# A change to a kernel

A Trainium2 kernel in raw Bass. Each change is traced through the code before it is run; then its result is given, and at the end why.

## The inputs

From the reference program:

~~~python
D_MODEL = 1024
BATCH = 1
SEQ = 256
DEPTH = 2
N_META = 16
GRID_W = 64
Q_BLOCK = 128
HEAD_DIM = 64
A_HEADS = D_MODEL // 256
A_VDIM = 2 * HEAD_DIM
B_HEADS = D_MODEL // 128
B_KV_HEADS = 2
C_HEADS = D_MODEL // 64
C_KV_HEADS = 2
WINDOW = 128
D_FF = 4 * D_MODEL
REL_BUCKETS = 32
REL_MAX_DIST = 128
REL_HEADS = A_HEADS + C_HEADS
ROPE_THETA = 10000.0
ROPE_AXIS_DIM = HEAD_DIM // 2
EPS = 1e-6
NEG_INF = -1e30
N_EVEN = (DEPTH + 1) // 2
N_ODD = DEPTH // 2
A_Q = A_HEADS * 2 * HEAD_DIM
A_K = A_HEADS * 2 * HEAD_DIM
A_V = A_HEADS * A_VDIM
B_Q = B_HEADS * HEAD_DIM
B_K = B_KV_HEADS * HEAD_DIM
B_V = B_KV_HEADS * HEAD_DIM
EVEN_SPLITS = (A_Q, A_Q + A_K, A_Q + A_K + A_V, A_Q + A_K + A_V + B_Q, A_Q + A_K + A_V + B_Q + B_K)
EVEN_IN = A_Q + A_K + A_V + B_Q + B_K + B_V
EVEN_MIX = A_HEADS * A_VDIM + B_HEADS * HEAD_DIM
C_Q = C_HEADS * HEAD_DIM
C_K = C_KV_HEADS * HEAD_DIM
ODD_SPLITS = (C_Q, C_Q + C_K)
ODD_IN = C_Q + 2 * C_K
ODD_MIX = C_HEADS * HEAD_DIM
def setup_inputs(seed=0):
    out = dict(first_inputs(seed))
    for name, value in second_inputs(seed + 1).items():
        if name != "x":
            out[name + "_2"] = value
    return out
def setup_inputs(seed=0):
    import zlib
    import numpy as np
    out = dict(_drawn_inputs(seed))
    spreads = {}
    factors = {'qk_norm': 2.93,
     'sinks': 8.0,
     'kv_norm_2': 4.58,
     'attn_norm_2': 8.0,
     'router_group_b_2': 6.098,
     'router_expert_b_2': 8.0}
    for name, (base, spread) in spreads.items():
        noise = np.random.default_rng([zlib.crc32(name.encode()), seed]).standard_normal(out[name].shape)
        drawn = base * np.exp(spread * noise) if base else spread * noise
        out[name] = __import__('jax').numpy.asarray(drawn.astype(out[name].dtype))
    for name, factor in factors.items():
        out[name] = (out[name] * factor).astype(out[name].dtype)
    return out
~~~

## The kernel

This version passes the check below. Parts that the changes do not touch are left out, as marked.

~~~python
import math
from contextlib import ExitStack
import numpy as np
import concourse.bass as bass
from concourse import mybir
F32 = mybir.dt.float32
F32R = mybir.dt.float32r
I32 = mybir.dt.int32
BF16 = mybir.dt.bfloat16
ALU = mybir.AluOpType
ACT = mybir.ActivationFunctionType
AX = mybir.AxisListType
P = 128
D = 1024
KC = D // P
META, REAL = 16, 256
T0 = META + REAL
EPS = 1e-6
SLOTS = 6
DENSE_SLOTS = 4
AHEAD = 3
TILE = 4096
DH = 64
A_HEADS, C_HEADS = 4, 16
BUCKETS = 32
# ... lines 26 to 38 left out
CONST = {}
# ... lines 40 to 46 left out
    CONST[_name] = (_at, _at + _w)
# ... lines 48 to 60 left out
def constants():
# ... lines 62 to 86 left out
    pos = i.astype(f)
# ... lines 88 to 113 left out
    first, room = np.zeros(EXPERTS, f), np.zeros(EXPERTS, f)
# ... lines 115 to 131 left out
    onehot = (bucket[None, :] == np.arange(BUCKETS)[:, None]).astype(f)
    return c, onehot[:, ::-1]
def program(nc, A, out, dbg=None):
    ctx = ExitStack()
    def sb(name, shape, dt=F32):
        return ctx.enter_context(nc.sbuf_tensor(name, shape, dt))
    def sem(name):
        return ctx.enter_context(nc.semaphore(name))
# ... lines 140 to 142 left out
        before = {}
# ... lines 144 to 151 left out
        assert key not in uses, key
# ... lines 153 to 156 left out
    quarters, quarter_of, read, segment_end = [], {}, [], {}
# ... lines 158 to 402 left out
    def plan_moe(l):
# ... lines 404 to 414 left out
        uses["moe", l, "entry"] = dict(before={e: max(n for f, n in last_on if f == e) for e in
# ... lines 416 to 495 left out
    for key in LOADS:
# ... lines 497 to 505 left out
        if key == ("ret_out", 3) or key == ("wo", 1):
            l = 0 if key[0] == "ret_out" else 1
            uses["moe", l, "tiles"] = list(holder)
            holder = [("moe", l)] * DENSE_SLOTS
            recent = [0, 3, 1, 2]
    PLAIN = {("kv", 2 + j): ("mv", j, 1) for j in range(2)}
    def tile_free(key):
        if key in PLAIN:
            return psum_full, uses[PLAIN[key]]["full"]
        return wl_ready, 1 + max(c for (name, j, q), c in quarter_of.items() if (name, j) == key)
    with nc.sbuf_tensor("ring", [P, SLOTS, TILE], F32) as ring:
        pass
# ... lines 518 to 523 stand in the diff
    xn = sb("xn", [P, KC, T0])
    SW = T0 + 1
    with nc.sbuf_tensor("ret_low", [P, 2 * KC, REAL], F32R) as yl:
        pass
    with nc.sbuf_tensor("ahead_a", [P, TILE], F32) as ahead_a:
        pass
    xh = sb("x_high", [P, KC, T0], F32R)
    with nc.sbuf_tensor("x_low", [P, KC, T0], F32R) as xl:
        pass
# ... lines 533 to 536 left out
    MLP_AT, GATE_AT = C_HEADS * TW + 2 * 4 * T0, 8192
    with nc.sbuf_tensor("before_hidden", [P, MLP_AT], F32):
        with nc.sbuf_tensor("hidden_high", [P, 2, 4, T0], F32R) as hh, \
             nc.sbuf_tensor("hidden_low", [P, 2, 4, T0], F32R) as hl:
            pass
    with nc.sbuf_tensor("before_gate", [P, GATE_AT], F32):
        with nc.sbuf_tensor("ret_high", [P, 2 * KC, REAL], F32R) as yh:
            pass
    EXPERT_AT = ARENA - 2048 - REAL
    RANK_AT = 6768
    AHEAD_AT = RANK_AT + 144
    with nc.sbuf_tensor("before_experts", [P, EXPERT_AT], F32):
        with nc.sbuf_tensor("results_high", [P, D], F32R) as yeh, \
             nc.sbuf_tensor("results_low", [P, D], F32R) as yel, \
             nc.sbuf_tensor("slot_token", [P, REAL], F32R) as oht:
# ... lines 552 to 557 stand in the diff
    small = sb("small", [P, 448])
    def const(name, *dims):
        a = cst[:, CONST[name][0]:CONST[name][1]]
        return a.rearrange("p (a b) -> p a b", a=dims[0]) if dims else a
    def expert_slot(s):
        return {6: ahead_a[:, :], 7: ahead_b}[s] if s >= SLOTS else ring[:, s, :]
    def slot(s, k=8):
        return expert_slot(s).rearrange("p (k n) -> p k n", k=k)
    pos = [0]
    def area(n, *dims, at=None):
        a = pos[0] if at is None else at
        if at is None:
            pos[0] += n
        assert a + n <= ARENA, (a, n)
        v = arena[:, a:a + n]
        if len(dims) == 2:
            v = v.rearrange("p (a b) -> p a b", a=dims[0])
        if len(dims) == 3:
            v = v.rearrange("p (a b c) -> p a b c", a=dims[0], b=dims[1])
        if len(dims) == 4:
            v = v.rearrange("p (a b c d) -> p a b c d", a=dims[0], b=dims[1], c=dims[2])
        return v
    spos = [0]
    def tiny(n, *dims):
        a = spos[0]
        spos[0] += n
        assert spos[0] <= 448
# ... lines 585 to 590 left out
    pos[0] = 0
# ... lines 592 to 602 left out
    spare = cst[:, CONST["decay"][0]:CONST["decay"][0] + 8 * T0].rearrange("p (a b) -> p a b", a=8)
    vT, head_rms, sub_sq, sub_rms = spare[:, 0:2, :], spare[:, 2:7, :], spare[:, 0:4, :], spare[:, 4:8, :]
    onehot = pT[0:BUCKETS, 0, 0, :, :].rearrange("p a b -> p (a b)")
    onehot_table = pT[0:BUCKETS, 0, 1, 0, 0:A_HEADS + C_HEADS]
    pos[0] = 0
# ... lines 608 to 611 left out
    S1 = cst[:, CONST["decay"][0]:CONST["decay"][0] + 6 * SW].rearrange("p (u m w) -> p u m w", u=3, m=2)
    kcraw, vcraw = S1[:, 2, 0, 0:T0], S1[:, 2, 1, 0:T0]
    bias_m = cst[:, CONST["decay"][0] + 6 * SW:CONST["decay"][0] + 6 * SW + C_HEADS * 2 * (META + 1)].rearrange(
        "p (h t w) -> p h t w", h=C_HEADS, t=2)
    assert CONST["decay"][0] + 8 * SW <= CONST["causal"][1]
    pT1 = area(2 * 2 * 3 * REAL, 2, 2, 3, REAL)
    pos[0] = C_HEADS * TW
    relu = area(4 * T0, 4, T0)
    hid = area(4 * T0, 4, T0)
    pos[0] = 0
# ... lines 622 to 625 left out
    assert pos[0] == GATE_AT + 16 * REAL
# ... lines 627 to 630 left out
    pos[0] = 0
    mq = area(8 * REAL, 8, REAL)
    mk = area(8 * REAL, 8, REAL)
    mv = area(2 * D, 2, D)
# ... lines 635 to 639 left out
    pos[0] = 0
    xnat = area(2 * D, 2, D)
    xn_flat = xn[:, :, :].rearrange("p a b -> p (a b)")
    xe = xn_flat[:, 0:8 * P].rearrange("p (a b) -> p a b", a=8)
    rowp = xn_flat[:, 8 * P:8 * P + 2 * REAL].rearrange("p (a b) -> p a b", a=2)
    eq = xn_flat[:, 8 * P + 2 * REAL:8 * P + 3 * REAL]
# ... lines 646 to 651 stand in the diff
    dg = area(4 * P, 2, 2, P)
    raw2 = area(8 * REAL, 8, REAL, at=0)
    lg = area(40, 2, 20)
    order = area(160, 10, 4, 4)
    rowsum, colsum = area(40, 10, 4), area(40, 10, 4)
    picks = area(80, 2, 10, 4)
    g4 = [area(8, 2, 4) for _ in range(2)]
# ... lines 659 to 693 left out
    assert pos[0] <= RANK_AT and AHEAD_AT + TILE <= EXPERT_AT, pos[0]
# ... lines 695 to 712 left out
    psum = ctx.enter_context(nc.psum_tensor("psum", [P, 8, 512], F32))
# ... lines 714 to 717 left out
    psum_full, act_drained, dve_drained = sem("psum_full"), sem("act_drained"), sem("dve_drained")
    folded = sem("folded")
    sum_full, sum_drained, r_ready = sem("sum_full"), sem("sum_drained"), sem("r_ready")
    drained = {"act": act_drained, "dve": dve_drained, "sum": sum_drained}
    pool_squared, gate_scaled, both_summed = sem("pool_squared"), sem("gate_scaled"), sem("both_summed")
    w_full = [sem(f"w_full{s}") for s in range(DENSE_SLOTS)]
    x_loaded, const_loaded, small_loaded = sem("x_loaded"), sem("const_loaded"), sem("small_loaded")
    oneh_loaded, tables_loaded, gains_loaded = sem("oneh_loaded"), sem("tables_loaded"), sem("gains_loaded")
    relrow_ready, relrow_saved, bias_a_loaded, bias_c_loaded = (sem("relrow_ready"), sem("relrow_saved"),
                                                               sem("bias_a_loaded"), sem("bias_c_loaded"))
    sq_ready, xn_ready, h_normed = sem("sq_ready"), sem("xn_ready"), sem("h_normed")
    dve_chain, act_chain = sem("dve_chain"), sem("act_chain")
    late_loaded, x_squared = sem("late_loaded"), sem("x_squared")
    headsq_ready, qk_normed, rope_done = sem("headsq_ready"), sem("qk_normed"), sem("rope_done")
    lam_exp, lam_prod, eps_set, zero_col = sem("lam_exp"), sem("lam_prod"), sem("eps_set"), sem("zero_col")
    max_ready, exp_done, probs_ready = sem("max_ready"), sem("exp_done"), sem("probs_ready")
    bias_masked, meta_saved, least = sem("bias_masked"), sem("meta_saved"), sem("least")
    subsq_ready, sub_done = sem("subsq_ready"), sem("sub_done")
    hid_ready, hh_ready, hl_ready = sem("hid_ready"), sem("hh_ready"), sem("hl_ready")
    wh_ready, wl_ready = sem("wh_ready"), sem("wl_ready")
    xh_ready, xl_ready = sem("xh_ready"), sem("xl_ready")
    ret_rot, ret_sT, ret_osq, ret_y = sem("ret_rot"), sem("ret_sT"), sem("ret_osq"), sem("ret_y")
# ... lines 740 to 745 stand in the diff
    moe = [dict((n, sem(f"moe{l}_{n}")) for n in
                ("pe", "onehot", "xe_act", "xe_dve", "oht", "silu", "hidden", "turned", "y_high", "y_low", "zeroed",
                 "chain", "half"))
           for l in range(2)]
    moe_w = [[sem(f"moe{l}_w{s}") for s in range(SLOTS + 2)] for l in range(2)]
    out_ready, out_saved = sem("out_ready"), sem("out_saved")
# ... lines 752 to 802 left out
    def _(sp):
        def load(key, pairs=None):
            t = tile[key]
            if t["after"] is not None:
                if t["after"][0] == "moe":
                    sp.wait_ge(moe[t["after"][1]]["pe"], pairs * 6 + pe_read[t["slot"] % 3])
                else:
                    sp.wait_ge(*tile_free(t["after"]))
            sp.dma_start(ring[:, t["slot"], :], A["w_dense"][t["n"], :, :]).then_inc(w_full[t["slot"]], 16)
        late = CONST["decay"][0]
# ... lines 813 to 828 left out
        def load_experts(l):
            dense = uses["moe", l, "tiles"]
# ... lines 831 to 843 left out
            def load_rest(p, load):
                for w in (1, 2):
                    sp.wait_ge(moe[l]["pe"], p * 6 + pe_read[w])
# ... lines 847 to 851 left out
            for p in range(1, EXPERTS // 2 - 1):
                if p < EXPERTS // 2 - 2:
                    n = p + 1 - FIXED // 2
                    e = [sp.value_load(expert_i[0:1, i:i + 1], min_val=FIXED, max_val=EXPERTS - 1) for i in (5 + n, 4 - n)]
                    sp.wait_ge(moe[l]["pe"], p * 6 + pe_read[0])
# ... lines 857 to 863 left out
            with sp.Fori(EXPERTS // 2 - 1, pairs) as p:
                e = [sp.value_load(expert_i[0:1, bass.ds(p * 2 + (x - FIXED), 1)], min_val=0, max_val=EXPERTS - 1)
                     for x in range(2)]
                for w in range(3):
                    sp.wait_ge(moe[l]["pe"], p * 6 + pe_read[w])
# ... lines 869 to 879 left out
        for key in LOADS:
            if key == ("in0", IN0[1]):
                sp.dma_start(onehot_table, A["rel_table"][:, :]).then_inc(oneh_loaded, 16)
                sp.dma_start(onehot[:, 0:NREL], A["onehot"][:, :]).then_inc(oneh_loaded, 16)
# ... lines 884 to 898 left out
    def _(pool):
# ... lines 900 to 907 left out
        def squares(l):
            m = MLP[l]
            cols = slice(0, m["T"])
# ... lines 911 to 914 left out
            def square(b, n, first=False):
# ... lines 916 to 918 left out
                pieces = slice(per * n, per * (n + 1))
# ... lines 920 to 928 left out
        def fold(i):
            c0, T, _, _ = NORMS[i]
            for x in range(2 if i == 5 else 1):
                part = squares2 if x else xn[:, :, c0:c0 + T]
                pool.wait_ge(sq_ready, sq_base[i] + 8 * x + 1)
                for c in range(1, KC):
# ... lines 935 to 937 left out
                    pool.tensor_tensor(part[:, 0, :], part[:, 0, :], part[:, c, :], ALU.add).then_inc(folded, 1)
# ... lines 939 to 945 left out
        for t in range(2):
            at = query_column(META + P * t)
            pool.tensor_copy(bias_m[:, :, t, 1:META + 1], keys_of(bias_c, at)[:, :, 0:META])
            ins = pool.tensor_scalar(bias_m[:, :, t, 0:1], sinks.unsqueeze(2), 8.0, None, ALU.mult)
        ins.then_inc(meta_saved, 1)
# ... lines 951 to 956 left out
        fold(2)
        fold(3)
        squares(1)
        fold(5)
        for l, last in enumerate((("ret_out", 7), ("wo", 3))):
            pool.wait_ge(psum_full, uses[last]["full"])
# ... lines 963 to 968 stand in the diff
    def _(pe):
        def take(key):
            for e, n in uses[key]["before"].items():
                pe.wait_ge(drained[e], n)
            return psum[:, uses[key]["banks"][0], :] if len(uses[key].get("banks", [0])) == 1 else None
# ... lines 974 to 986 left out
        def columns(key, high, low, T, split=None, idle=0):
# ... lines 988 to 991 left out
            for c in range(per):
                pe.wait_ge(wl_ready, c0 + c + 1)
                for k in range(KC):
                    if split is not None and c == 0:
                        pe.wait_ge(xl_ready, split_base[split] + (k + 1))
                    mm = three(o[:, c * T:(c + 1) * T], c0 + c, k, slice(k * P, (k + 1) * P), high[:, k, :],
# ... lines 998 to 1043 left out
        def scores0(s):
# ... lines 1045 to 1054 left out
            for m in range(2):
                mm = pe.matmul(psum[0:b - a, 2 * (s % 2) + m, 0:T0], q[64 * m:64 * m + 64, a:b],
                               k[64 * m:64 * m + 64, 0:T0], start=True, stop=True)
            mm.then_inc(psum_full, 1)
        def turn0(s):
# ... lines 1060 to 1063 left out
            for m in range(1 if j < 4 else 2):
                for kt, (ka, kb) in enumerate(KT):
                    mm = pe.transpose(psum[0:kb - ka, 4 + m, kt * P:kt * P + b - a], S0[0:b - a, s % 3, m, ka:kb],
# ... lines 1067 to 1086 left out
        def half_product(key, chunks, first, last):
            o = take(key) if first else psum[:, uses[key]["banks"][0], :]
            c0 = uses[key]["quarter"]
            pe.wait_ge(wl_ready, c0 + 1)
            for k in chunks:
                i = k - 4 if k >= 4 else k + 4
                pe.wait_ge(xl_ready, split_base["att0"] + i + 1)
                w = slice(2 * P * (k % 4) + P * (key[1] % 2), 2 * P * (k % 4) + P * (key[1] % 2) + P)
# ... lines 1095 to 1099 left out
        for key, a, b in (("relrow_a", 0, 512), ("relrow_b", 512, NREL)):
            o = take(key)
            pe.matmul(o[0:A_HEADS + C_HEADS, 0:b - a], onehot_table, onehot[:, a:b], start=True,
# ... lines 1103 to 1299 left out
        for j in range(4):
            take(("ret_v", j))
            b0, c0 = uses["ret_v", j]["banks"][0], uses["ret_v", j]["quarter"]
            for q in range(4):
                pe.wait_ge(wl_ready, c0 + q + 1)
                for half in range(2):
                    k = 2 * q + half
                    w = slice(512 * half, 512 * half + 512)
                    for tt in range(2):
                        o, t = psum[:, b0 + tt, :], slice(META + tt * P, META + (tt + 1) * P)
# ... lines 1310 to 1325 left out
        for h in range(RET_H + 1):
            if h < RET_H:
# ... lines 1328 to 1330 left out
                for c in range(4):
                    o = psum[:, b0 + c // 2, REAL * (c % 2):REAL * (c % 2) + REAL]
# ... lines 1333 to 1343 left out
        def router_scores(l, chunks):
            o = psum[:, uses["logit", l]["banks"][0], :]
            for c in chunks:
                pe.wait_ge(raw_squared, 4 * l + c // 2 + 1)
                pe.wait_ge(raw_ready, 8 * l + c + 1)
                for tt in range(2):
                    t = slice(META + tt * P, META + (tt + 1) * P)
                    pe.matmul(o[:, 40 + tt:41 + tt], raw2[:, c, tt * P:(tt + 1) * P], const("ones")[:, 0:1],
                              start=(c == 0 and tt == 0), stop=(c == KC - 1), skip_group_check=True)
                    mm = pe.matmul(o[:, 20 * tt:20 * tt + 20], xn[:, c, t], rw[l][:, c, :], start=False,
                                   stop=(c == KC - 1), skip_group_check=True)
            return mm
        for n in range(8):
# ... lines 1357 to 1362 left out
            half = slice(8 * (n // 4), 8 * (n // 4) + 8)
            o = take(("ret_out", n))
            c0 = uses["ret_out", n]["quarter"]
            for c in range(2):
                pe.wait_ge(wl_ready, c0 + c + 1)
                for k in range(KC):
                    if n % 4 == 0 and c == 0 and k % 4 == 0:
                        pe.wait_ge(xl_ready, split_base["ret"] + 8 * (n // 4) + k + 4)
                    mm = three(o[:, c * REAL:(c + 1) * REAL], c0 + c, k, slice(k * P, (k + 1) * P), yh[:, half, :][:, k, :],
# ... lines 1372 to 1375 left out
        def experts(l):
            M = moe[l]
            router_scores(l, range(4 if l else 6, KC)).then_inc(psum_full, 1)
            for n in range(4):
                o = take(("nat", l, n))
                tt, fh = n // 2, n % 2
                for c in range(4):
                    mm = pe.transpose(o[:, c * P:(c + 1) * P], xn[:, 4 * fh + c, META + tt * P:META + (tt + 1) * P],
# ... lines 1384 to 1394 left out
            def scatter(done):
                for c in range(KC):
                    for high, part in enumerate((yel, yeh)):
                        mm = pe.matmul(psum[:, 4 + c // 2, REAL * (c % 2):REAL * (c % 2) + REAL],
                                       part[:, c * P:(c + 1) * P], oht[:, :], start=False, stop=done and high == 1,
                                       skip_group_check=True)
                    if done and c % 2:
                        mm.then_inc(psum_full, 1)
                return mm
# ... lines 1404 to 1411 stand in the diff
            def both(w, bank, x_, k, cols, start, stop, wide):
                n = P - WIDE if wide else HALF
                for a in range(0, P, n):
                    mm = pe.matmul(psum[a:a + n, bank, :], x_[:, k, a:a + n], w[a >= (WIDE if wide else HALF)][:, k, cols],
                                   start=start, stop=stop)
                return mm
            got(("nat", l, 3))
            pe.wait_ge(M["zeroed"], 1)
            for b in range(4):
                pe.matmul(psum[:, 4 + b, :], yeh[:, 0:P], yeh[:, 0:512], start=True, stop=True).then_inc(M["pe"], 1)
            take(("gather", l))
            keep_busy(psum[:, 0, :], 4)
            pe.wait_ge(M["onehot"], 1)
            gather(True)
            def late_routing():
# ... lines 1427 to 1432 left out
                for tt in range(2):
                    for kk in range(2):
                        mm = pe.matmul(o[:, 0:PAIRS], mdoh[:, 2 * tt + kk, :], cw[:, 2 * tt + kk, :],
                                       start=(tt + kk == 0), stop=(tt + kk == 2))
                mm.then_inc(psum_full, 1)
            def pair(p, gates, gate_loads, wide=False, first=False):
# ... lines 1439 to 1442 left out
                for g in range(2):
# ... lines 1444 to 1447 left out
                    for k in range(KC):
                        mm = both(w, g, xe, k, slice(0, 512), k == 0, k == KC - 1, wide)
# ... lines 1450 to 1454 left out
                scatter(False).then_inc(M["pe"], 1)
                pe.wait_ge(M["hidden"], p + 1)
                if first:
                    got(("rows", l))
                    got(("slotw", l))
                for f in range(4):
# ... lines 1461 to 1466 stand in the diff
                    pe.wait_ge(moe_w[l][3 * x + 2], p * 16 + 16)
                for f in range(4):
                    for half in range(2):
                        mm = both([slot(2, 4), slot(5, 4)], 2 + half, hmid, f, slice(512 * half, 512 * half + 512),
                                  f == 0, f == 3, wide)
                mm.then_inc(M["pe"], 1)
# ... lines 1473 to 1483 left out
            keep_busy(psum[:, 0, :], 5)
# ... lines 1485 to 1500 left out
        def values2(j, tt):
            rows(("mv", j, tt), weights(("kv", 2 + j)), 0, 512, xn, META + tt * P, META + (tt + 1) * P)
        def half_product2(key, chunks):
# ... lines 1504 to 1506 left out
            for k in chunks:
                pe.wait_ge(xl_ready, split_base["moba"] + k + 1)
                for c in range(2):
                    w = slice(2 * P * (k % 4) + P * c, 2 * P * (k % 4) + P * c + P)
# ... lines 1511 to 1517 left out
        for tt in range(2):
            values2(0, tt)
# ... lines 1520 to 1565 left out
    def _(act):
        chain = [0]
        def link(ins):
            chain[0] += 1
            ins.then_inc(act_chain, 1)
            act.wait_ge(act_chain, chain[0])
        def full(key):
            act.wait_ge(psum_full, uses[key]["full"])
            b = uses[key]["banks"]
            return psum[:, b[0], :] if len(b) == 1 else psum[:, b[0]:b[0] + 2, :]
        def drain(key, dst, src, func=ACT.Copy, **kw):
# ... lines 1577 to 1582 left out
        def split_weights(upto, last_down=None):
            while done[0] < min(upto, segment_end[segment[0]]):
# ... lines 1585 to 1590 left out
                if c == segment_end[0]:
                    act.wait_ge(moe[0]["pe"], last_down)
                act.activation(split_view(wh, (name, j), c), quarter_view((name, j), q), ACT.Copy).then_inc(wh_ready, 1)
# ... lines 1594 to 1596 left out
        def split_input(name, pieces, src, dst, ready):
            for c in range(pieces):
# ... lines 1599 to 1601 left out
                act.activation(dst[:, c, :], src[:, c, :], ACT.Copy).then_inc(xh_ready, 1)
        def norm(i):
# ... lines 1604 to 1609 left out
            act.activation(rms[:, 0, 0:T], o[:, 0:T], ACT.Sqrt, bias=eps[:, 0:1], scale=1.0 / D).then_inc(act_drained, 1)
# ... lines 1611 to 1626 left out
        def root(i):
            _, T, _, _ = NORMS[i]
            act.wait_ge(sum_full, SUMS[i])
            o = psum[:, uses["norm", i]["banks"][0], :]
            act.activation(rms[:, 0, 0:T], o[:, 0:T], ACT.Sqrt, bias=eps[:, 0:1], scale=1.0 / D).then_inc(sum_drained, 1)
# ... lines 1632 to 1635 left out
        for c in range(KC):
            act.activation(xh[:, c, :], hT[:, c, :], ACT.Copy, scale=gain[:, c:c + 1]).then_inc(xh_ready, 1)
        split_weights(1)
        drain(("norm", 0), rms[:, 0, :], lambda o: o[:, 0:T0], ACT.Sqrt, bias=eps[:, 0:1], scale=1.0 / D)
# ... lines 1640 to 1646 left out
        def values_turned(j):
# ... lines 1648 to 1650 left out
            act.activation(dst[0:META, 2, :], o[0:META, 2 * P:3 * P], ACT.Copy).then_inc(act_drained, 1)
# ... lines 1652 to 1668 left out
        def exponentials(s):
# ... lines 1670 to 1678 left out
            for m in range(2):
                ins = act.activation(S0[0:n, s % 3, m, :], src[0:n, m, 0:T0], ACT.Exp, bias=nm[0:n, s % 2, m:m + 1],
                                     scale=0.125 if j >= 4 else -1.0, accum_out=rsum[0:n, s % 2, m:m + 1])
            ins.then_inc(exp_done, 1)
# ... lines 1683 to 1685 left out
        def turned0(s):
# ... lines 1687 to 1694 left out
            act.activation(pT[0:META, j % 2, 2, 0:M, a:b], o[0:META, 0:M, 2 * P:2 * P + b - a],
                           ACT.Copy).then_inc(act_drained, 1)
# ... lines 1697 to 1701 left out
        for s in range(N0 + 5):
# ... lines 1703 to 1721 left out
            for h in HIGH0.get(s, ()):
                act.wait_ge(sub_done, h + 1)
                act.activation(xh[:, h, :], xn[:, h, :], ACT.Copy).then_inc(xh_ready, 1)
# ... lines 1725 to 1729 left out
        act.activation(xh[:, 3, :], xn[:, 3, :], ACT.Copy).then_inc(xh_ready, 1)
        for n in range(8):
            stay_ahead(("ob", n))
        def mlp(l):
# ... lines 1734 to 1738 left out
            def split(x, i):
# ... lines 1740 to 1742 left out
                act.activation(split_view(wh, key, m["quarter"] + x), quarter_view(key, x % 4),
                               ACT.Copy).then_inc(wh_ready, 1)
            def relu_piece(b, q, parity, first=False):
# ... lines 1746 to 1752 left out
                act.activation(relu[:, pieces * n:pieces * (n + 1), 0:T],
                               psum[:, bk, 0:pieces * T].rearrange("p (c t) -> p c t", c=pieces),
                               ACT.Relu).then_inc(act_drained, 1)
            def high(b, n, parity, first=False):
# ... lines 1757 to 1761 left out
                piece = slice(pieces * n, pieces * (n + 1))
                act.activation(hh[:, parity, piece, 0:T], hid[:, piece, 0:T], ACT.Copy).then_inc(hh_ready, 1)
# ... lines 1764 to 1793 left out
        act.activation(vc[:, 0:2, :], o[:, 0:2 * P].rearrange("p (k d) -> p k d", k=2), ACT.Copy)
        act.activation(vc[0:META, 2, :], o[0:META, 2 * P:3 * P], ACT.Copy).then_inc(act_drained, 1)
        stay_ahead(("qc", 1))
        for s in range(N1 + 3):
# ... lines 1798 to 1803 left out
            if s < N1:
                act.wait_ge(dve_drained, uses["score1", s]["drained"])
                for m in range(2):
                    ins = act.activation(S1[:, s % 3, m, :], S1[:, s % 3, m, :], ACT.Exp, bias=nm[:, s % 2, m:m + 1],
                                         scale=-1.0, accum_out=rsum[:, s % 2, m:m + 1])
                ins.then_inc(exp_done, 1)
            for c in SPLIT1.get(s, ()):
                act.wait_ge(act_drained, uses["pv1", c]["drained"])
                act.wait_ge(psum_full, uses["qc", 7]["full"])
                act.activation(xh[:, c, META:T0], xn[:, c, META:T0], ACT.Copy).then_inc(xh_ready, 1)
            if 2 <= s < N1 + 2:
                j, t = UNITS1[s - 2]
                o = full(("turn1", s - 2))
                act.activation(pT1[:, j % 2, :, 0:2, t * P:t * P + P],
                               o[:, :, 0:2 * P].rearrange("p m (k q) -> p m k q", k=2), ACT.Copy)
                act.activation(pT1[0:META, j % 2, :, 2, t * P:t * P + P], o[0:META, :, 2 * P:3 * P],
                               ACT.Copy).then_inc(act_drained, 1)
# ... lines 1821 to 1823 left out
        act.activation(xh[:, 7, META:T0], xn[:, 7, META:T0], ACT.Copy).then_inc(xh_ready, 1)
# ... lines 1825 to 1829 left out
        for n in range(8):
            stay_ahead(("ret_qk", n))
            if n == 2:
                act.wait_ge(sum_full, SUMS[5])
                o = psum[:, uses["norm", 5]["banks"][0], :]
                act.wait_ge(both_summed, 1)
                act.activation(rms[:, 0, 0:REAL], rms[:, 0, 0:REAL], ACT.Sqrt).then_inc(both_summed, 1)
                act.activation(rms4, o[:, 0:REAL], ACT.Sqrt, bias=eps[:, 0:1], scale=1.0 / D).then_inc(sum_drained, 1)
# ... lines 1838 to 1844 left out
        def gated(g):
            act.wait_ge(ret_y, g + 1)
            for c in range(4 * g, 4 * g + 4):
                act.activation(yh[:, c, :], ro[:, c, :], ACT.Copy).then_inc(xh_ready, 1)
        for h in range(RET_H + 1):
            if h < RET_H:
                o = full(("ret_o", h)).rearrange("p b (c t) -> p (b c) t", c=2)
                act.activation(ro[:, 4 * h:4 * h + 4, :], o, ACT.Copy).then_inc(act_drained, 1)
# ... lines 1853 to 1873 left out
        def experts(l):
            M = moe[l]
# ... lines 1876 to 1879 left out
            for n in range(4):
                drain(("nat", l, n), xnat[:, n // 2, 512 * (n % 2):512 * (n % 2) + 512], lambda o: o,
# ... lines 1882 to 1886 left out
            def gathered(value):
                act.wait_ge(M["pe"], value)
                act.activation(xe[:, 0:4, :], psum[:, 0, :].rearrange("p (c s) -> p c s", c=4),
                               ACT.Copy).then_inc(M["xe_act"], 1)
            act.wait_ge(M["half"], 1)
            act.activation(xe[:, 0:4, :], psum[:, 0, :].rearrange("p (c s) -> p c s", c=4), ACT.Copy).then_inc(M["xe_act"], 1)
# ... lines 1893 to 1898 stand in the diff
                act.activation(sg, psum[:, 0, :], ACT.Silu).then_inc(M["silu"], 1)
                act.wait_ge(M["pe"], p * 6 + 9)
                act.activation(hmid[:, :, :], psum[:, 2, :].rearrange("p (f s) -> p f s", f=4),
                               ACT.Copy).then_inc(M["turned"], 1)
                gathered(p * 6 + 10)
                act.wait_ge(M["pe"], p * 6 + 11)
                act.activation(yeh[:, :].rearrange("p (h n) -> p h n", h=2), psum[:, 2:4, :], ACT.Copy,
# ... lines 1906 to 1919 left out
        for c in range(KC):
            act.activation(xh[:, c, META:T0], hT[:, c, META:T0], ACT.Copy,
# ... lines 1922 to 1929 left out
        for tt in range(2):
            fill_drained(("mv", 0, tt))
# ... lines 1932 to 1934 left out
        for s in range(HEADS2 + 3):
            if s in FILL2 and FILL2[s][0] != "mv":
                stay_ahead(FILL2[s])
            if s < HEADS2:
                act.wait_ge(dve_drained, uses["mscore", s]["drained"])
                for t, (a, b) in enumerate(((0, P), (P, 384))):
                    ins = act.activation(mS[:, s % 3, a:b], mS[:, s % 3, a:b], ACT.Exp, bias=nm[:, s % 2, t:t + 1],
                                         scale=-1.0, accum_out=rsum[:, s % 2, t:t + 1])
                ins.then_inc(mexp, 1)
            for c in SPLIT2.get(s, ()):
                act.wait_ge(act_drained, uses["mpv", c]["drained"])
                act.wait_ge(psum_full, uses["mq", 3]["full"])
                act.activation(xh[:, c, META:T0], xn[:, c, META:T0], ACT.Copy).then_inc(xh_ready, 1)
# ... lines 1948 to 1954 left out
        act.activation(xh[:, 7, META:T0], xn[:, 7, META:T0], ACT.Copy).then_inc(xh_ready, 1)
# ... lines 1956 to 1961 left out
    def _(v):
        chain = [0]
        def link(ins):
            chain[0] += 1
            ins.then_inc(dve_chain, 1)
            v.wait_ge(dve_chain, chain[0])
        def full(key):
            v.wait_ge(psum_full, uses[key]["full"])
            b = uses[key]["banks"]
            return psum[:, b[0], :] if len(b) == 1 else psum[:, b[0]:b[0] + 2, :]
# ... lines 1972 to 1974 left out
        def split_weights(upto):
            while done[0] < min(upto, segment_end[segment[0]]):
# ... lines 1977 to 1979 left out
                v.tensor_tensor(split_view(wl, (name, j), c), quarter_view((name, j), q),
                                split_view(wh, (name, j), c).bitcast(F32), ALU.subtract).then_inc(wl_ready, 1)
# ... lines 1982 to 1984 left out
        def low(name, c, src, high, dst):
            v.wait_ge(xh_ready, split_base[name] + c + 1)
            v.tensor_tensor(dst[:, c, :], src[:, c, :], high[:, c, :].bitcast(F32), ALU.subtract).then_inc(xl_ready, 1)
# ... lines 1988 to 1995 left out
        def spread(name, c0, T, g):
            for c in range(KC):
                v.wait_ge(xh_ready, split_base[name] + c + 1)
                v.scalar_tensor_tensor(out=xl[:, c, c0:c0 + T], in0=hT[:, c, c0:c0 + T],
                                       scalar=gain[:, 8 * g + c:8 * g + c + 1], in1=xh[:, c, c0:c0 + T].bitcast(F32),
                                       op0=ALU.mult, op1=ALU.subtract).then_inc(xl_ready, 1)
        def mean_square(i):
            T = NORMS[i][1]
            v.wait_ge(sum_full, SUMS[i])
            v.tensor_scalar(rms[:, 0, 0:T], psum[:, uses["norm", i]["banks"][0], 0:T], 1.0 / D, EPS, ALU.mult,
# ... lines 2006 to 2044 left out
        def rope_keys(x):
            v.tensor_tensor(ropet[:, 0, :], full(("kdup", x))[:, 0:T0], const("cosb"), ALU.mult).then_inc(dve_drained, 1)
# ... lines 2047 to 2052 left out
            link(v.tensor_tensor(ropet[:, 1, :], qb[:, n, :], const("cosb"), ALU.mult))
# ... lines 2054 to 2080 left out
        def maxima(s):
# ... lines 2082 to 2091 left out
            for m in range(2):
                ins = v.tensor_tensor_reduce(out=S0[0:n, s % 3, m, :], in0=o[0:n, m, 0:T0], in1=b, scale=-0.125,
                                             scalar=-NEG, op0=ALU.add, op1=ALU.min, accum_out=nm[0:n, par, m:m + 1])
            ins.then_inc(dve_drained, 1)
# ... lines 2096 to 2114 left out
        def low_output(k):
            v.wait_ge(xh_ready, split_base["att0"] + (k - 4 if k >= 4 else k + 4) + 1)
            v.tensor_tensor(xl[:, k, :], xn[:, k, :], xh[:, k, :].bitcast(F32), ALU.subtract).then_inc(xl_ready, 1)
# ... lines 2118 to 2155 left out
        def mlp(l):
# ... lines 2157 to 2161 left out
            def split(x, i):
# ... lines 2163 to 2165 left out
                v.tensor_tensor(split_view(wl, key, c), quarter_view(key, x % 4), split_view(wh, key, c).bitcast(F32),
                                ALU.subtract).then_inc(wl_ready, 1)
            def low_hidden(b, n, parity):
# ... lines 2169 to 2172 left out
                v.tensor_tensor(hl[:, parity, piece, 0:T], hid[:, piece, 0:T], hh[:, parity, piece, 0:T].bitcast(F32),
                                ALU.subtract).then_inc(hl_ready, 1)
# ... lines 2175 to 2209 left out
        for x in range(2):
            ins = v.memset(kc[:, x, 0:1], 0.0)
        ins.then_inc(zero_col, 1)
# ... lines 2213 to 2232 left out
        for s in range(N1 + 3):
            if s < N1:
# ... lines 2235 to 2241 left out
                for m in range(2):
                    ins = v.tensor_tensor_reduce(out=S1[:, s % 3, m, 0:META + 1], in0=o[:, m, 0:META + 1],
                                                 in1=bias_m[:, 2 * j + m, t, :], scale=-0.125, scalar=-NEG, op0=ALU.add,
                                                 op1=ALU.min, accum_out=nms[:, s % 2, m:m + 1])
                ins.then_inc(least, 1)
                v.wait_ge(least, s + 1)
                for m in range(2):
                    ins = v.tensor_tensor_reduce(out=S1[:, s % 3, m, META + 1:SW], in0=o[:, m, META + 1:SW],
# ... lines 2250 to 2252 left out
                ins.then_inc(dve_drained, 1)
# ... lines 2254 to 2274 left out
        for c in range(KC):
            v.wait_ge(xh_ready, split_base["norm5"] + c + 1)
            v.scalar_tensor_tensor(out=xl[:, c, META:T0], in0=hT[:, c, META:T0], scalar=gain45[:, c:c + 1],
                                   in1=xh[:, c, META:T0].bitcast(F32), op0=ALU.mult, op1=ALU.subtract).then_inc(xl_ready, 1)
        def doubly_normed():
            v.wait_ge(sum_full, SUMS[5])
            o = psum[:, uses["norm", 5]["banks"][0], :]
            r, r45 = rms[:, 0, 0:REAL], rms[:, 1, 0:REAL]
            link(v.tensor_scalar(r, o[:, 0:REAL], EPS / D, EPS * EPS, ALU.mult, ALU.add))
            v.scalar_tensor_tensor(out=r, in0=o[:, REAL:512], scalar=1.0 / D, in1=r, op0=ALU.mult,
# ... lines 2285 to 2288 left out
            link(v.tensor_tensor(ropes[:, 0:2, :], cst[:, CONST["cosr"][0]:CONST["sinr"][1]].rearrange("p (a b) -> p a b", a=2),
# ... lines 2290 to 2298 left out
        def rotate(n):
# ... lines 2300 to 2310 left out
            v.tensor_tensor(dst[:, 0, :], rtmp[:, 0, :], rtmp[:, 2, :], ALU.subtract)
# ... lines 2312 to 2360 left out
        def experts(l):
            M = moe[l]
            v.tensor_copy(rank_w[:, 0, :], const("before"))
# ... lines 2364 to 2368 left out
            v.tensor_scalar(rtok, o[:, 40:42], 1.0 / D, EPS, ALU.mult, ALU.add).then_inc(rtok_sq, 1)
# ... lines 2370 to 2372 left out
            for tt in range(2):
                ins = v.scalar_tensor_tensor(out=lg[:, tt, :], in0=o[:, 20 * tt:20 * tt + 20], scalar=rtok[:, tt:tt + 1],
                                             in1=rbias[l], op0=ALU.mult, op1=ALU.add)
            ins.then_inc(dve_drained, 1)
# ... lines 2377 to 2383 left out
            link(v.tensor_tensor(rowsum, rowsum, colsum, ALU.subtract))
# ... lines 2385 to 2388 left out
            for kk in range(2):
                ins = v.tensor_tensor(m16[:, kk, :, :].rearrange("p a (g e) -> p a g e", g=4), by_t[:, kk, :, 1:5, :],
                                      group.unsqueeze(3).to_broadcast([P, 2, 4, 4]), ALU.mult)
            link(ins)
            v.tensor_tensor(sel16[:, :, :], m16[:, 0, :, :], m16[:, 1, :, :], ALU.add).then_inc(sel_ready, 1)
            link(v.tensor_reduce(gm, lg[:, :, 0:4], AX.X, ALU.max))
            v.tensor_tensor(g4[0], lg[:, :, 0:4], gm.unsqueeze(2).to_broadcast([P, 2, 4]), ALU.subtract).then_inc(gexp_in, 1)
            link(v.tensor_tensor(picked, m16, lg[:, :, 4:20].unsqueeze(1).to_broadcast([P, 2, 2, 16]), ALU.mult))
            link(v.tensor_reduce(two_logits, picked, AX.X, ALU.add))
            v.tensor_tensor(dm, two_logits[:, 1, :], two_logits[:, 0, :], ALU.subtract).then_inc(eexp_in, 1)
            o = full(("rank", l))
            counts = o[:, 32:48]
            rank = o[:, 0:32].rearrange("p (a b) -> p a b", a=2)
            iota = const("iota").unsqueeze(1).to_broadcast([P, 4, P])
            def flat(a):
                return a.rearrange("p a b -> p (a b)")
            def compare(at):
# ... lines 2406 to 2412 stand in the diff
            link(v.tensor_tensor(early_at, m16[:, :, :, 0:2], early.unsqueeze(1).to_broadcast([P, 2, 2, 2]), ALU.mult))
            link(v.tensor_reduce(early_row.rearrange("p t k -> p k t"), early_at, AX.X, ALU.add))
# ... lines 2415 to 2421 stand in the diff
            twelve = [P, RANKED, RANKED]
            link(v.tensor_tensor(ahead12, key12.unsqueeze(1).to_broadcast(twelve), key12.unsqueeze(2).to_broadcast(twelve),
                                 ALU.is_gt))
            link(v.tensor_reduce(rank12, ahead12, AX.X, ALU.add))
            link(v.tensor_tensor(held12, rank12.unsqueeze(2).to_broadcast(twelve),
                                 const("by_place").unsqueeze(1).to_broadcast(twelve), ALU.is_equal))
# ... lines 2428 to 2431 left out
            link(v.tensor_tensor(excess, counts, room16, ALU.subtract))
# ... lines 2433 to 2435 left out
            v.tensor_tensor(beyond16, rank, room16.unsqueeze(1).to_broadcast([P, 2, 16]), ALU.subtract)
# ... lines 2437 to 2461 left out
            v.tensor_tensor(cw, beyond[:, :, 0:PAIRS], beyond[:, :, 1:W], ALU.subtract)
# ... lines 2463 to 2483 left out
            link(v.tensor_copy(cur, const("part")))
# ... lines 2485 to 2491 left out
            def gathered():
                v.tensor_copy(xe[:, 4:8, :], psum[:, 1, :].rearrange("p (c s) -> p c s", c=4)).then_inc(M["xe_dve"], 1)
            def loop_link(ins, p, n):
                ins.then_inc(M["chain"], 1)
                v.wait_ge(M["chain"], p * 4 + (n + 1))
            with v.Fori(0, pairs) as p:
# ... lines 2498 to 2500 left out
                v.tensor_tensor(hs, sg, psum[:, 1, :], ALU.mult).then_inc(M["hidden"], 1)
# ... lines 2502 to 2512 left out
                v.scalar_tensor_tensor(out=yel[:, :].rearrange("p (h n) -> p h n", h=2), in0=psum[:, 2:4, :],
                                       scalar=wcur[:, 0:1], in1=yeh[:, :].bitcast(F32).rearrange("p (h n) -> p h n", h=2),
                                       op0=ALU.mult, op1=ALU.subtract).then_inc(M["y_low"], 1)
# ... lines 2516 to 2523 left out
        cosm, sinm = mropes[:, 0, :], mropes[:, 1, :]
        def rope2(name, n, dst):
# ... lines 2526 to 2530 left out
            link(v.tensor_tensor(two, raw, cosm.unsqueeze(1).to_broadcast([P, 2, REAL]), ALU.mult))
            v.wait_ge(dve_drained, uses[name + "rot", n]["drained"])
            v.tensor_tensor(two, two, mrot, ALU.add).then_inc(rope_done, 1)
        for n in range(4):
            stay_ahead(("mk", n))
            if n == 0:
                stay_ahead(("mk", 1))
                normed(7)
                link(v.tensor_tensor(mropes, cst[:, CONST["cosm"][0]:CONST["sinm"][1]].rearrange("p (a b) -> p a b", a=2),
# ... lines 2540 to 2551 left out
        for s in range(HEADS2 + 3):
            if s < HEADS2:
# ... lines 2554 to 2556 left out
                for t, (a, b) in enumerate(((0, P), (P, 384))):
                    ins = v.tensor_tensor_reduce(out=mS[:, s % 3, a:b], in0=o[:, a:b], in1=const("causal")[:, a:b],
                                                 scale=-float(P) ** -0.5, scalar=-NEG, op0=ALU.add, op1=ALU.min,
                                                 accum_out=nm[:, s % 2, t:t + 1])
                ins.then_inc(dve_drained, 1)
# ... lines 2562 to 2594 left out
def kernel(**inputs):
# ... lines 2596 to 2623 left out
    tables, onehot = constants()
# ... lines 2625 to 2650 left out
~~~

## The check

Each version is built for the chip and then run in the instruction-level simulator with its race detector on. The run must end, and the outputs must be finite and agree with the reference within bounds. A version can fail by a data race, a semaphore race, a deadlock, NaN or inf, wrong values, a read of memory that it has not written, or a refusal by the build. The simulator fills memory that was never written with NaN and refuses most reads of bytes that still belong to an earlier tile.

## Change 1, to the kernel above

~~~diff
--- before.py
+++ after.py
@@ -518,6 +518,9 @@
     sb("ring_dense", [P, DENSE_SLOTS * TILE])
     wh = sb("weight_high", [P, 4, P * KC], F32R)
     wl = sb("weight_low", [P, 4, P * KC], F32R)
+    with nc.sbuf_tensor("before_nat", [P, CONST["cosb"][0]], F32):
+        with nc.sbuf_tensor("nat_high", [P, 2, D], F32R) as xnh:
+            pass
     cst = sb("constants_sb", [P, NCONST])
     gain = sb("gains_sb", [P, NGAIN])
     hT = sb("hT", [P, KC, T0])
@@ -552,6 +555,11 @@
             pass
     with nc.sbuf_tensor("before_rank", [P, RANK_AT], F32):
         with nc.sbuf_tensor("rank_weights", [P, 2, P], BF16) as rank_w, nc.sbuf_tensor("sel16", [P, 2, 16], BF16) as sel16:
+            pass
+    with nc.sbuf_tensor("nat_low", [P, 2, D], F32R) as xnl:
+        pass
+    with nc.sbuf_tensor("before_onehot", [P, 2 * D + 3 * 512], F32):
+        with nc.sbuf_tensor("onehot_r", [P, 2, P], F32R) as ohr:
             pass
     arena = sb("arena", [P, ARENA])
     ahead_b = arena[:, AHEAD_AT:AHEAD_AT + TILE]
@@ -646,6 +654,7 @@
     sg = area(512)
     hs = area(512)
     hmid = area(4 * P, 4, P)
+    assert pos[0] == 2 * D + 3 * 512 and CONST["cosm"][0] - CONST["cosb"][0] >= 2 * D
     oh = area(2 * P, 2, P)
     eq4 = area(4 * P, 4, P)
     mdoh = area(4 * P, 4, P)
@@ -740,6 +749,7 @@
     mmax, mexp, mprob = sem("mmax"), sem("mexp"), sem("mprob")
     raw_ready, raw_squared, rtok_sq, rtok_ready = sem("raw_ready"), sem("raw_squared"), sem("rtok_sq"), sem("rtok_ready")
     rank_w_ready = sem("rank_w_ready")
+    nat_high, nat_low = sem("nat_high_ready"), sem("nat_low_ready")
     gexp_in, gexp, eexp_in, eexp = sem("gexp_in"), sem("gexp"), sem("eexp_in"), sem("eexp")
     sel_ready, route_ready, item_ready = sem("sel_ready"), sem("route_ready"), sem("item_ready")
     rows_in, slotw_in = sem("rows_in"), sem("slotw_in")
@@ -963,6 +973,11 @@
             for a in (yeh[:, :], yel[:, :], oht[:, :]):
                 ins = pool.memset(a.bitcast(F32), 0.0)
             ins.then_inc(moe[l]["zeroed"], 1)
+            pool.wait_ge(moe[l]["pe"], 5)
+            pool.wait_ge(nat_high, l + 1)
+            for tt in range(2):
+                ins = pool.tensor_tensor(xnl[:, tt, :], xnat[:, tt, :], xnh[:, tt, :].bitcast(F32), ALU.subtract)
+            ins.then_inc(nat_low, 1)
             if l == 0:
                 fold(7)
     @block.tensor
@@ -1404,8 +1419,12 @@
             def gather(first=False):
                 for c in range(KC):
                     for tt in range(2):
-                        mm = pe.matmul(psum[:, c // 4, P * (c % 4):P * (c % 4) + P], xnat[:, tt, c * P:(c + 1) * P],
-                                       oh[:, tt, :], start=(tt == 0), stop=(tt == 1))
+                        o, part = psum[:, c // 4, P * (c % 4):P * (c % 4) + P], slice(c * P, (c + 1) * P)
+                        if first:
+                            mm = pe.matmul(o, xnat[:, tt, part], oh[:, tt, :], start=(tt == 0), stop=(tt == 1))
+                        else:
+                            pe.matmul(o, xnl[:, tt, part], ohr[:, tt, :], start=(tt == 0), stop=False)
+                            mm = pe.matmul(o, xnh[:, tt, part], ohr[:, tt, :], start=False, stop=(tt == 1))
                     if first and c == 3:
                         mm.then_inc(M["half"], 1)
                 mm.then_inc(M["pe"], 1)
@@ -1461,6 +1480,8 @@
                     mm = pe.transpose(psum[:, 2, f * P:(f + 1) * P], hs[:, f * P:(f + 1) * P], const("ident"))
                 mm.then_inc(M["pe"], 1)
                 pe.wait_ge(M["onehot"], p + 2)
+                if first:
+                    pe.wait_ge(nat_low, l + 1)
                 gather()
                 pe.wait_ge(M["turned"], p + 1)
                 for x in range(2):
@@ -1893,6 +1914,9 @@
             act.wait_ge(M["pe"], 5)
             act.activation(xe[:, 4:8, :], psum[:, 1, :].rearrange("p (c s) -> p c s", c=4), ACT.Copy).then_inc(M["xe_dve"], 1)
             act.wait_ge(route_ready, l + 1)
+            for tt in range(2):
+                ins = act.activation(xnh[:, tt, :], xnat[:, tt, :], ACT.Copy)
+            ins.then_inc(nat_high, 1)
             pairs = act.value_load(pairs_i[0:1, 0:1], min_val=EXPERTS // 2, max_val=PAIRS)
             with act.Fori(0, pairs) as p:
                 act.wait_ge(M["pe"], p * 6 + 6)
@@ -2406,7 +2430,7 @@
                 return v.tensor_tensor(eq4, iota, flat(at).unsqueeze(2).to_broadcast([P, 4, P]), ALU.is_equal)
             def one_hots(at):
                 by_k = eq4.rearrange("p (t k) s -> p t k s", t=2)
-                v.tensor_tensor(oh, by_k[:, :, 0, :], by_k[:, :, 1, :], ALU.add).then_inc(M["onehot"], 1)
+                v.tensor_tensor(ohr[:, :, :], by_k[:, :, 0, :], by_k[:, :, 1, :], ALU.add).then_inc(M["onehot"], 1)
                 return v.tensor_scalar(gpw, at, -float(P), None, ALU.add)
             link(v.tensor_tensor(early, rank[:, :, 0:2], const("pair0").unsqueeze(1).to_broadcast([P, 2, 2]), ALU.add))
             link(v.scalar_tensor_tensor(out=early, in0=rank[:, :, 0:2], scalar=float(HALF), in1=early, op0=ALU.is_lt, op1=ALU.mult))
@@ -2415,7 +2439,7 @@
             link(v.scalar_tensor_tensor(out=eq4, in0=iota, scalar=1.0, in1=flat(early_row).unsqueeze(2).to_broadcast([P, 4, P]),
                                         op0=ALU.add, op1=ALU.is_equal))
             by_k = eq4.rearrange("p (t k) s -> p t k s", t=2)
-            v.tensor_tensor(oh, by_k[:, :, 0, :], by_k[:, :, 1, :], ALU.add).then_inc(M["onehot"], 1)
+            v.tensor_tensor(ohr[:, :, :], by_k[:, :, 0, :], by_k[:, :, 1, :], ALU.add).then_inc(M["onehot"], 1)
             v.wait_ge(M["onehot"], 1)
             link(v.scalar_tensor_tensor(out=key12, in0=counts[:, FIXED:], scalar=float(EXPERTS), in1=const("tie"),
                                         op0=ALU.mult, op1=ALU.add))
~~~

### Trace

1. The diff, hunk by hunk.
- Allocation 1: `xnh` is F32R [P,2,D], laid over `cst` from column `CONST["cosb"][0]`, 2048 words.
- Allocation 2: `xnl` is F32R [P,2,D] at the arena start; `ohr` is F32R [P,2,P] at arena word 2*1024+3*512 = 3584.
- An assert on `pos[0]` and on the cosb to cosm distance.
- Semaphores `nat_high` and `nat_low`.
- Pool: waits pe 5 and `nat_high`, then writes `xnl`.
- PE: later gathers become two F32R products per `tt`; the first stays fp32.
- PE: a `nat_low` wait in the first pair.
- Act: writes `xnh` before its loop.
- DVE: both one-hot writes go to `ohr` instead of `oh`.

2. Do the aliases land where intended? `xnat = area(2 * D, 2, D)` starts at word 0, and `nat_low` is taken at the stack position that `arena` receives next, so `xnl` is exactly `xnat`. The assert puts `oh` at 3584 words (14336 bytes), the end of "before_onehot", so `ohr` and `oh` share bytes. `rank_w` is placed by the same construction. The largest new temporary, 3584+256 words, lies far inside the arena, and `xnh` ends inside `cst`. Permanent space does not grow.

3. The first gather reads `oh`, which nothing writes by that name now. The bytes are written through `ohr` with sums of comparison results, small integers that survive F32R rounding. `M["onehot"]` still reaches 1 from that write, and PE has `pe.wait_ge(M["onehot"], 1)` before `gather(True)`. Hence no unwritten bytes and no changed value.

4. Pool overwrites `xnat` in place. Three earlier accesses matter.
- PE reads in the first gather: four dummy matmuls each increment `M["pe"]`, giving 4, and the gather's last matmul gives 5. Pool waits for 5. MATMULs complete in program order by the Trainium skill's "TensorE: Matmul & The Clock Gate", so the increment covers all sixteen products.
- Act reads for `xnh`: `ins.then_inc(nat_high, 1)` sits on the second activation; Pool waits `l + 1`. ScalarE's queue is strict FIFO, so the `tt=0` read precedes the `tt=1` completion.
- The drains that wrote `xnat`: they precede the first gather through PE's wait `got(("nat", l, 3))`, whose body is left out.
The Pool instruction has out and in0 on identical addresses, each element read before its own write. Each Q7 core owns the same partitions in both instructions, and the two `tt` halves are disjoint.

5. Does Act see complete `xnat`? Its own earlier drains could be in flight, and FIFO issue alone is not visibility. Before the new copies stands `act.wait_ge(M["pe"], 5)`, and PE reached 5 only after waiting for the drains. That chain orders both halves.

6. The second and later gathers. In pair 0 PE waits `M["onehot"], p + 2` = 2, then `nat_low` l+1, then runs 8 chunks by 2 `tt` by 2 parts = 32 matmuls. `nat_low` gets one increment per layer, so values 1 and 2 match l=0 and l=1; the last of Pool's two instructions carries it. Is the first, `tt=0`, instruction possibly unfinished on another core? Instruction completion needs all eight cores, and each core takes its queue in order, so completion of the second implies each core finished its share of the first. A middle pair needs no new wait, since `xnl` and `xnh` stay constant. The closing pairs read the same bytes.

7. Do pair counts hold? The new branch ends in a single `mm.then_inc(M["pe"], 1)`, as the old one did. `M["half"]` is incremented only when `first`, and only for c == 3. `p * 6 + 10` is therefore unchanged. The `mm` name in the later branch is bound to the `xnh` product, last in order.

8. PSUM flags: for each chunk the `xnl` product with `tt=0` has start True; the following `xnh` 0, `xnl` 1 and `xnh` 1 have start False, and the last has stop True. The next chunk's start clears the whole bank's bits by the PSUM page of the Trainium skill, but the prior chunk's accumulation is already complete and its data stays. Bank 0 takes chunks 0 to 3 and bank 1 takes 4 to 7, with 128 columns each. The sums are right: high plus low times an exact one-hot.

9. Operand legality. Both operands of each new matmul are F32R; `scatter` already uses that pairing. `xnh` is written by an activation with F32R output as `xh` is, and `ohr` by DVE as `xl` is. `xnl` is a Pool subtraction from SBUF inputs to SBUF, with `.bitcast(F32)` on `xnh`. Pool touches no PSUM. Whether an F32R Pool output has an earlier example lies in left-out lines; the Trainium skill does not say it is barred.

10. Deadlock? Act's copies need `route_ready`, which it already awaited, and then feed Pool. Pool's waits are pe 5, reached before pair 0, and `nat_high`. PE blocks on `nat_low` inside pair 0, after its gate products and transposes; neither Act's copies nor Pool needs that gather. Pool's `fold(7)` comes after the new work at l=0 and needs `sq_ready` from the later norm, so the delay is harmless.

11. What does `xnh` destroy in `cst`? The range from cosb spans 2048 words and stops before cosm by the assert, so `mropes` keeps its tables. The question is `const("causal")`, read by the MoBA scores after layer 0. If decay follows cosb and sinb, causal's end is at least cosb + 544 + 8*273 = cosb + 2728. With its 384 columns as read, its start is at or beyond 2344, past 2048. The exact table order is left out, so iota, ident and the ranking constants cannot be placed from the printed lines. The readers of cosb, cosr and decay are finished by the time Act passes `route_ready`.

12. Layer 1 and the moba buffers. `mq` and `mk` reuse arena words 0 to 4095 after layer 0; PE's final gather follows `nat_low`, so Pool's write is ordered ahead through PE. At l=1 Act rewrites `xnh` only after pe 5 of that layer, which follows all layer-0 gathers on PE.

13. Weighing. No printed line gives a certain fault. The riskiest new access is Pool's in-place write over `xnat`, closed by `pool.wait_ge(moe[l]["pe"], 5)` with `pool.wait_ge(nat_high, l + 1)`. The remaining doubt is the hidden constant layout under `xnh`. The forecast is a pass.

Verdict before the run: it passes the check (chance of passing: 80 in 100).

### Result

The version read memory that it had not written, or went out of bounds.

~~~text
RuntimeError: Attempt to read data for sbuf tensor arena (id: 38) accessed memory that's potentially conflicting with
  - onehot_r (line 562, 
~~~

## Trying a fix

The message, cut after "line 562", refuses a read made through `arena` because its bytes now belong to `onehot_r`. `ohr` starts at word 2*1024 + 3*512 = 3584, where `oh` starts. The change made the early one-hot write use `ohr`; that write raises `M["onehot"]` to 1, PE passes `pe.wait_ge(M["onehot"], 1)`, and `gather(True)` still reads `oh[:, tt, :]`, a view of `arena`. Step 3 accepted this because the addresses agree, but the last write was made under the other tensor's name. Writer and reader must use one name. The first gather is deliberately fp32, so its early write should return to `oh`; `one_hots` keeps `ohr` for the F32R gathers. The printed `xnl` and `xnh` readers already match their writers' names.

~~~diff
--- before.py
+++ after.py
@@ -2440,5 +2440,5 @@
                                         op0=ALU.add, op1=ALU.is_equal))
             by_k = eq4.rearrange("p (t k) s -> p t k s", t=2)
-            v.tensor_tensor(ohr[:, :, :], by_k[:, :, 0, :], by_k[:, :, 1, :], ALU.add).then_inc(M["onehot"], 1)
+            v.tensor_tensor(oh, by_k[:, :, 0, :], by_k[:, :, 1, :], ALU.add).then_inc(M["onehot"], 1)
             v.wait_ge(M["onehot"], 1)
             link(v.scalar_tensor_tensor(out=key12, in0=counts[:, FIXED:], scalar=float(EXPERTS), in1=const("tie"),
~~~

The first gather now reads `oh` after a write to `oh`, as in the passing kernel, and every later printed gather reads `ohr` after `one_hots` writes it. Addresses, waits, counts and space totals are unchanged. Layer 1 writes `oh` again before reading it. The remaining risk is `xnh`: its 2048 words in `cst` may cover a constant read later through `cst`, which the same refusal would reveal. The left-out table order cannot settle that. Chance of passing: 79 in 100.

The patched version passed the check.

The run confirms that writing and reading the first one-hots both through `oh` satisfies the check, and no refusal over `xnh` appeared; the patched version was not run on a chip. The program does the same as before: same bytes, same values, same order, so the patch only quiets the check. It gives up the `ohr` name on the early write and nothing of the F32R gathers. No other printed place needs mending.

## Why change 1 failed

The deciding rule is in the message and in the stated check: most reads are refused where the bytes still belong to another tensor, here the one through whose name they were last written. Before the change both the write and the read used `oh`, so both went through `arena`.

By the code only the checker objects: the assert on `pos[0]` makes the addresses equal, the semaphore orders the write before the read, and the values are small integers. The failing version was not run on a chip.

The trace in hindsight. Step 3 went wrong. It saw that `oh` is something "which nothing writes by that name now" and then argued "The bytes are written through `ohr`", ending with "Hence no unwritten bytes". It assumed that equal addresses and a semaphore are enough. The changed early write beside the unchanged operand `oh[:, tt, :]` in the `first` branch shows the mismatch. The kernel's habit points the same way: F32R data needed as fp32 is read through its own tensor, as in `xh[:, k, :].bitcast(F32)` and `yeh[:, :].bitcast(F32)`.

Step 2 was right that `ohr` and `oh` share bytes, but ownership by name was never tested against that overlap. Step 13 repeats the error: "No printed line gives a certain fault" is false, since the changed write to `ohr` and the unchanged read of `oh` are both printed. It names Pool's write over `xnat` as the riskiest access, but that write is ordered as step 4 says, and the patched version passes with it in place. The counts in steps 6, 7 and 8 recount correctly.

To carry over. When a change moves a write to an overlapping tensor with another name, list every read of those bytes up to their next write and check that each uses the tensor of the last writer, with a bitcast if the dtype differs. Equal addresses and a semaphore do not satisfy this checker.
